# A change to a kernel

A Trainium2 kernel in raw Bass. Each change is traced through the code before it is run; then its result is given, and at the end why.

## The inputs

From the reference program:

~~~python
D_MODEL = 1024
BATCH = 1
SEQ = 256
DEPTH = 1
HEAD_DIM = 64
N_HEADS_TOTAL = D_MODEL // HEAD_DIM
N_HEADS_MOBA = N_HEADS_TOTAL // 2
N_HEADS_SWA = N_HEADS_TOTAL - N_HEADS_MOBA
N_KV_SWA = 2
GQA_GROUP = N_HEADS_SWA // N_KV_SWA
MIX_WIDTH = N_HEADS_TOTAL * HEAD_DIM
MOBA_BLOCK = 256
MOBA_TOPK = 3
MOBA_QCHUNK = 16
SWA_WINDOW = 128
N_BUCKETS = 32
MAX_DISTANCE = 128
D_FF = 4 * D_MODEL
EPS = 1e-6
W_A = N_HEADS_MOBA * HEAD_DIM
W_QB = N_HEADS_SWA * HEAD_DIM
W_KVB = N_KV_SWA * HEAD_DIM
D_IN = 3 * W_A + W_QB + 2 * W_KVB
MLSTM_HEADS = 4
MLSTM_DH = 128
MLSTM_W = MLSTM_HEADS * MLSTM_DH
MLSTM_CHUNK = 128
CONV_W = 5
N_MGATES = 4 * MLSTM_HEADS
DIFF_HEADS = 4
DIFF_DH = 64
DIFF_DV = 2 * DIFF_DH
DIFF_QK_W = DIFF_HEADS * 2 * DIFF_DH
DIFF_W = DIFF_HEADS * DIFF_DV
Q_BLOCK = 128
OFF_MQ = 0
OFF_MK = OFF_MQ + MLSTM_W
OFF_MV = OFF_MK + MLSTM_W
OFF_MO = OFF_MV + MLSTM_W
OFF_MG = OFF_MO + MLSTM_W
OFF_DQ = OFF_MG + N_MGATES
OFF_DK = OFF_DQ + DIFF_QK_W
N_BRANCH = 2
def setup_inputs(seed=0):
    out = dict(first_inputs(seed))
    for name, value in second_inputs(seed + 1).items():
        if name != "x":
            out[name + "_2"] = value
    return out
def setup_inputs(seed=0):
    import zlib
    import numpy as np
    out = dict(_drawn_inputs(seed))
    spreads = {}
    factors = {'sinks': 6.57,
     'b1': 4.704,
     'b2': 8.0,
     'norm_mix_g_2': 6.773,
     'conv_b_2': 8.0,
     'mlstm_norm_g_2': 8.0,
     'diff_lam_2': 5.033,
     'diff_norm_g_2': 8.0,
     'norm_ffn_g_2': 8.0,
     'norm_f_g_2': 5.704}
    for name, (base, spread) in spreads.items():
        noise = np.random.default_rng([zlib.crc32(name.encode()), seed]).standard_normal(out[name].shape)
        drawn = base * np.exp(spread * noise) if base else spread * noise
        out[name] = __import__('jax').numpy.asarray(drawn.astype(out[name].dtype))
    for name, factor in factors.items():
        out[name] = (out[name] * factor).astype(out[name].dtype)
    return out
~~~

## The kernel

This version passes the check below. Parts that the changes do not touch are left out, as marked.

~~~python
from contextlib import ExitStack
import math
import numpy as np
import concourse.bass as bass
from concourse import mybir
ALU = mybir.AluOpType
ACT = mybir.ActivationFunctionType
AX_X = mybir.AxisListType.X
F32 = mybir.dt.float32
BF16 = mybir.dt.bfloat16
F32R = mybir.dt.float32r
P = 128
S = 256
D = 1024
NT = S // P
KD = D // P
HD = 64
# ... lines 18 to 23 left out
EXPERTS = 16
CAP = 32
# ... lines 26 to 35 left out
PRELUDE = N_ADA0 + N_WIN + N_ADA12 + N_WOUT + N_W1 + N_W2 + N_MIX2 + N_GATES2 + N_UP + N_WOUT2
UNIT = 4 * SLOT
# ... lines 38 to 41 left out
GROUP = 4
# ... lines 43 to 63 left out
C_SLOTROW = C_IDENT + P
# ... lines 65 to 71 left out
B_CONVW, B_CONVB, B_NMIX, B_NFFN, B_MLN, B_DNG, B_ROWS = 0, 40, 48, 56, 64, 68, 69
# ... lines 73 to 86 left out
    half = BUCKETS // 2
# ... lines 88 to 93 left out
def build_program(nc, A, out, bias_scratch):
    with ExitStack() as ctx:
        def sb(name, shape, dt=F32):
            return ctx.enter_context(nc.sbuf_tensor(name, shape, dt))
        def sems(text):
            return [ctx.enter_context(nc.semaphore(n)) for n in text.split()]
# ... lines 100 to 102 left out
        ARENA = 16896
        arena = sb("arena", [P, ARENA])
        arena_at = nc.sbuf_base - 4 * ARENA
# ... lines 106 to 112 left out
        slotrow = const[:, C_SLOTROW:C_SLOTROW + CAP]
# ... lines 114 to 118 left out
        xres = sb("xres", [P, NT, D])
        xres_at = nc.sbuf_base - 4 * NT * D
        hT = sb("hT", [P, KD, S])
        hT_at = nc.sbuf_base - 4 * KD * S
        ybuf = sb("ybuf", [P, NT, D])
        work = sb("work", [P, NT, D])
        cols = sb("cols", [P, A_ROWS + B_ROWS])
        colA = cols[:, 0:A_ROWS]
        colB = cols[:, A_ROWS:A_ROWS + B_ROWS]
        ones = sb("ones", [P, P])
        stats = sb("stats", [P, 7, 6])
# ... lines 130 to 134 left out
        crep_at = nc.sbuf_base - 4 * 2 * 256
# ... lines 136 to 143 left out
        router = sb("router", [P, KD, EXPERTS])
# ... lines 145 to 169 left out
        att_logits = hT[:, :, :].rearrange("p k s -> p (k s)")[:, 0:1536].rearrange("p (b h n) -> p b h n", b=2, h=2)
        probs = work[:, :, :].rearrange("p t d -> p (t d)")[:, 0:1536].rearrange("p (b h n) -> p b h n", b=2, h=2)
# ... lines 172 to 185 left out
        mv = view(16768, 16, 2)
        bn6 = view(16800, 16, 6)
        wg = view(9760, KD, 100)
        mixin = ybuf
        hA = nc.alloc_sbuf_tensor_at("hA", [P, 2, MH, S], F32R, offset=hT_at)
        mixT = mixin[:, :, :].rearrange("p t d -> p (t d)").rearrange("p (k s) -> p k s", k=KD)
# ... lines 192 to 197 stand in the diff
        weighted = nc.alloc_sbuf_tensor_at("weighted", [P, 2, NT, 4, CAP], F32, offset=const_at + 4 * C_KEEPF)
        top_rows = nc.alloc_sbuf_tensor_at("top_rows", [P, 3, S], F32, offset=const_at + 4 * C_ONEHOT)
        left = top_rows[0:EXPERTS, 0:2, :]
        taken = top_rows[0:EXPERTS, 2, :]
        router_s = mgate[:, :, :].rearrange("p k n -> p (k n)")
        aff = router_s[:, 0:32].rearrange("p (t e) -> p t e", t=NT)
        rankc = router_s[:, 32:64].rearrange("p (t e) -> p t e", t=NT)
        best8 = router_s[0:EXPERTS, 64:96].rearrange("p (n m) -> p n m", n=4)
        aff_s = router_s[:, 96:104]
# ... lines 207 to 210 left out
        sixth = [ahead[:, c * D:(c + 1) * D] for c in range(4)] + [ahead_y[:, 0:D], ahead_y[:, D:2 * D], ahead_x, ahead_c]
        expert_rows = nc.alloc_sbuf_tensor_at("expert_rows", [P, 4, 512], F32, offset=xres_at)
        silu, hid, ye = expert_rows[:, 0, :], expert_rows[:, 1, :], expert_rows[:, 3, :]
        hidT = expert_rows[:, 2, :].rearrange("p (c j t) -> p c j t", c=4, j=4)
        PS = ctx.enter_context(nc.psum_tensor("PS", [P, 8, 512], F32))
# ... lines 216 to 221 left out
        (slots_used, ident_in, consts_in, c_in, x_in, rows_in, rows_in_pool, late_in, mg_in, ones_set, cols_turned, cols_set, bias_rows, bias_row_set,
# ... lines 223 to 246 left out
        (logit16, negmax16, exp16, aff_set, aff_rows, best_set, left_set, taken_set, rank_set, rank_cols, sel_set, sel_rest_set,
         weighted_set, seeded, gathered, xe_out) = sems(
# ... lines 249 to 252 left out
        ahead_loaded, ahead_x_loaded, ahead_c_loaded, fourth_factor, fourth_normed, wout2_first, final_set, out_stored = sems("ahead_loaded ahead_x_loaded ahead_c_loaded fourth_factor fourth_normed wout2_first final_set out_stored")
        squared, root_set = sems("squared root_set")
        N1, POST1, N2, POST2, N3, N4, NLAST = range(7)
# ... lines 256 to 259 left out
        normed, turned = sems("normed turned")
        placed = sems("placed_dve placed_act")
        act_rounded, act_split = sems("act_rounded act_split")
        att_rounded, att_split, ff_split = sems("att_rounded att_split ff_split")
        T1, T2, T3, TBRANCH, T4 = range(5)
# ... lines 265 to 277 left out
        def round_slot(eng, g):
            n = SPLIT.index(g)
            arrived(eng, g)
            if n >= 2:
                eng.wait_ge(slots_used, used(SPLIT[n - 2]))
            for piece in pieces():
                nc.scalar.activation(halves(g, 0)[:, piece], slot(g)[:, piece], ACT.Copy).then_inc(slot_rounded, 1)
# ... lines 285 to 291 left out
        def after(g, k=2):
# ... lines 293 to 299 left out
        def halved(u):
            return u in (APART + 1, EXPERTS * UNITS_EACH - 1)
        def second_of(u):
            return 16 * sum(halved(unit_of(n)) for n in range(fill_of(u) % BUFFERS, fill_of(u) + 1, BUFFERS))
        def everywhere(row, n):
            return bass.AP(row.tensor, row.offset, [[0, P], [1, n]])
        class Chain:
            def __init__(self, eng, sem):
                self.eng, self.sem, self.n = eng, sem, 0
            def __call__(self, instruction):
                self.n += 1
                instruction.then_inc(self.sem, 1)
                self.eng.wait_ge(self.sem, self.n)
# ... lines 313 to 318 stand in the diff
        w1, w2 = by_rows(A["w1"][0]), by_rows(A["w2"][0])
        w_in2, w_out2 = by_rows(A["w_in_2"][0]), by_rows(A["w_out_2"][0])
        up_a, up_b = by_rows(A["w_up_a_2"][0]), by_rows(A["w_up_b_2"][0])
        def k8(g):
            return slot(g).rearrange("p (k n) -> p k n", k=KD)
        def k4(g):
# ... lines 325 to 339 left out
        for half in range(2):
# ... lines 341 to 360 left out
        def _(sp):
            sp.dma_start(xres[:, :, :], A["x"][0].rearrange("(t p) d -> p t d", p=P)).then_inc(x_in, 16)
            down = A["w_down_e_2"][0].rearrange("e (q p c) n -> e q p (c n)", q=2, p=P)
            gate_up = [A[n][0].rearrange("e (p h k) n -> e h p (k n)", p=P, h=2) for n in ("w_gate_e_2", "w_up_e_2")]
            for g, (dst, src) in enumerate(loads):
# ... lines 366 to 368 left out
                if g == G_GATES2 + 4:
                    sp.dma_start(ahead[:, :], down[0, 1][:, 0:4 * D]).then_inc(ahead_loaded, 16)
# ... lines 371 to 376 left out
                if g == G_WIN + 8:
                    sp.dma_start(router[:, :, :], A["w_router_2"][0].rearrange("(k p) e -> p k e", p=P)).then_inc(late_in, 16)
                    sp.dma_start(gain_rows[:, :], A["norm_ffn_g_2"][0].rearrange("(p k) -> p k", p=P)).then_inc(late_in, 16)
                    sp.dma_start(mgate[:, :, :], w_in2[:, :, GATE0:GATE0 + 16]).then_inc(mg_in, 16)
                if g == G_ADA12 + 2:
# ... lines 382 to 385 left out
                    sp.dma_start(b2bc, everywhere(A["b2"], D)).then_inc(late_in, 16)
                    sp.dma_start(G1, everywhere(A["norm_gains"][0, 1], D)).then_inc(late_in, 16)
                    sp.dma_start(G2, everywhere(A["norm_gains"][0, 3], D)).then_inc(late_in, 16)
                if g >= RING_P:
                    if g - RING_P in SPLIT:
                        split_done(sp, g - RING_P)
                    else:
                        sp.wait_ge(slots_used, used(g - RING_P))
                sp.dma_start(dst(g), src).then_inc(loaded[g % RING_P], 16)
            for u in range(1, EXPERTS * UNITS_EACH):
                e, kind, n = u // UNITS_EACH, u % UNITS_EACH, fill_of(u)
                b = n % BUFFERS
                if u == 1:
                    sp.wait_ge(mixed, 2)
                    sp.dma_start(ahead_y, down[0, 1][:, 4 * D:6 * D]).then_inc(ahead_loaded, 16)
                if u == 2:
                    split_done(sp, PRELUDE - 3)
                if u == 3:
                    sp.wait_ge(slots_used, PRELUDE)
                if u == APART:
                    sp.wait_ge(logit16, 1)
                    sp.dma_start(ahead_x, down[0, 1][:, 6 * D:7 * D]).then_inc(ahead_x_loaded, 16)
                    sp.wait_ge(rank_cols, 1)
                    sp.dma_start(ahead_c, down[0, 1][:, 7 * D:8 * D]).then_inc(ahead_c_loaded, 16)
# ... lines 410 to 416 left out
                if u == EXPERTS * UNITS_EACH - 1:
                    sp.dma_start(expert_ring[:, FILL[b], 0:4 * D], src[:, 0:4 * D]).then_inc(unit_loaded[b], 16)
                    sp.wait_ge(pairs_used, 2 * unit_of(n - BUFFERS) + 2)
                    for sem, first, last in zip(tail_loaded, (4, 6, 7), (6, 7, 8)):
                        part = slice(first * D, last * D)
                        sp.dma_start(expert_ring[:, FILL[b], part], src[:, part]).then_inc(sem, 16)
                    continue
                for half, sem in enumerate((unit_loaded[b], second_loaded[b])):
                    part = slice(half * UNIT // 2, (half + 1) * UNIT // 2)
                    if half == 1:
                        sp.wait_ge(pairs_used, 2 * unit_of(n - BUFFERS) + 2)
                    sp.dma_start(expert_ring[:, FILL[b], part], src[:, part]).then_inc(sem, 16)
            for t in range(NT):
                for half in range(2):
                    c = slice(512 * half, 512 * (half + 1))
                    sp.wait_ge(final_set, 2 * t + half + 1)
                    sp.dma_start(out[0, t * P:(t + 1) * P, c], work[:, t, c]).then_inc(out_stored, 16)
            sp.wait_ge(out_stored, 16 * 2 * NT)
        @block.tensor
        def _(pe):
            def turn(out_, in_, n=P):
                return nc.tensor.transpose(out_, in_, ident[0:n, 0:n])
# ... lines 439 to 463 left out
            def weights_still(g, bank):
                w = parts(g, KD)
                for m in range(2):
                    mm = channels_out(PS[:, bank, m * S:(m + 1) * S], w, slice(m * P, (m + 1) * P), hR, ALL_K)
                mm.then_inc(slots_used, 1)
            def keep_awake(bank, times):
                for _ in range(times):
                    nc.tensor.matmul(PS[:, bank, 0:S], ident, dist[:, 0:S], start=True, stop=True)
# ... lines 472 to 474 left out
            def raw_channels(g, bank, t):
                for m in range(2):
                    for k in range(KD):
                        mm = nc.tensor.matmul(PS[:, bank, m * S + t * P:m * S + (t + 1) * P],
                                              k8(g)[:, k, m * P:(m + 1) * P], hT[:, k, t * P:(t + 1) * P],
                                              start=(k == 0), stop=(k == KD - 1))
                return mm
            def tokens_still(g, half, bank):
                for t in range(NT):
                    mm = tokens_half(g, half, PS[:, bank + t, :], t)
                mm.then_inc(slots_used, 1)
            def turn_tile(n, src, base, t):
                pe.wait_ge(normed, 2 * n + t + 1)
# ... lines 488 to 495 stand in the diff
                        mm.then_inc(turned, 1)
            def turn_tiles(n, src, base):
                for t in range(NT):
                    turn_tile(n, src, base, t)
            def ada(g, k, bank):
                arrived(pe, g)
                for j in range(4):
                    mm = nc.tensor.matmul(PS[32 * j:32 * j + 32, bank, :], crep[:, k, :],
                                          slot(g)[:, 512 * j:512 * (j + 1)], start=(k == 0), stop=(k == 7),
                                          tile_position=(0, 32 * j))
                mm.then_inc(slots_used, 1)
            def turn_mod(r, bank):
                for q in range(4):
                    mm = turn(PS[:, bank, q * P:(q + 1) * P], modrow[:, r, q * P:(q + 1) * P])
                mm.then_inc(mod_turned, 1)
            pe.wait_ge(crep_set, 1)
            for k in range(8):
                ada(G_ADA0 + k, k, 2)
                if k == 2:
                    pe.wait_ge(ident_in, 16)
                    turn_tiles(T1, work, 4)
                if k == 5:
# ... lines 518 to 520 left out
                    turn(PS[:, 0, A_ROWS:A_ROWS + B_ROWS], rowsB[:, :], B_ROWS).then_inc(cols_turned, 1)
# ... lines 522 to 526 left out
            for t in range(NT):
                pe.wait_ge(placed[0], 2 * T1 + t + 1)
                pe.wait_ge(placed[1], 2 * T1 + t + 1)
# ... lines 530 to 532 left out
            mm.then_inc(slots_used, 1)
            pe.wait_ge(act_split, 2 * T1 + 2)
            for i in range(N_WIN):
# ... lines 536 to 550 left out
                else:
# ... lines 552 to 555 left out
                    mm.then_inc(slots_used, 1)
# ... lines 557 to 578 left out
            def turn_pair(p):
# ... lines 580 to 582 left out
                for h in range(2):
# ... lines 584 to 586 left out
                    turn(PS[:, 2 + h, S:S + P], pr[:, P:S]).then_inc(probs_turned, 1)
# ... lines 588 to 625 left out
            for i in range(2):
                wout(i, 0)
                wout(i, 1).then_inc(slots_used, 1)
# ... lines 629 to 631 left out
            wout(2, 1).then_inc(slots_used, 1)
            wout(3, 1).then_inc(slots_used, 1)
# ... lines 634 to 641 left out
            pe.wait_ge(placed[0], 2 * T2 + 1)
            pe.wait_ge(placed[1], 2 * T2 + 1)
# ... lines 644 to 646 left out
            pe.wait_ge(placed[0], 2 * T2 + 2)
            pe.wait_ge(placed[1], 2 * T2 + 2)
            raw_channels(G_MLP, 0, 1).then_inc(slots_used, 1)
# ... lines 650 to 659 left out
            for half in range(2):
# ... lines 661 to 666 left out
                for i in these:
                    if i < N_W2 - 2:
# ... lines 669 to 671 left out
                        mm.then_inc(slots_used, 1)
# ... lines 673 to 675 left out
            mlp_out(N_W2 - 2, 1, 1).then_inc(slots_used, 1)
            mlp_out(N_W2 - 1, 1, 1).then_inc(slots_used, 1)
            for t in range(NT):
# ... lines 679 to 682 left out
                pe.wait_ge(placed[0], 2 * T3 + t + 1)
                pe.wait_ge(placed[1], 2 * T3 + t + 1)
# ... lines 685 to 691 left out
            mm.then_inc(slots_used, 1)
# ... lines 693 to 767 left out
            def turn_branch(br, bank):
                for t in range(NT):
                    if br == 0:
                        pe.wait_ge(normed, 2 * TBRANCH + t + 1)
# ... lines 772 to 775 left out
                    mm.then_inc(turned, 1)
            def project(i):
# ... lines 778 to 781 left out
                mm.then_inc(slots_used, 1)
# ... lines 783 to 789 left out
            last_gates(1).then_inc(slots_used, 1)
# ... lines 791 to 802 left out
            def seed(t):
                pe.wait_ge(mixed, t + 1)
                for half in range(2):
                    mm = nc.tensor.matmul(PS[:, 4 + 2 * t + half, :], ident, xres[:, t, 512 * half:512 * (half + 1)],
                                          start=True, stop=False, skip_group_check=True)
                mm.then_inc(seeded, 1)
            def wout2(i, t):
                return tokens_half(G_WOUT2 + i, i % 2, PS[:, 4 + 2 * t + i // 2, :], t, seeded=True)
            seed(0)
            pe.wait_ge(act_split, 2 * TMIXED + 1)
            wout2(0, 0)
            seed(1)
            wout2(0, 1).then_inc(slots_used, 1)
# ... lines 816 to 836 stand in the diff
                mm = turn(PS[0:EXPERTS, 1, t * P:(t + 1) * P], aff[:, t, :])
            mm.then_inc(aff_rows, 1)
            keep_awake(3, 10)
            pe.wait_ge(rank_set, 1)
            for t in range(NT):
                mm = turn(PS[:, 0, 32 + t * EXPERTS:32 + (t + 1) * EXPERTS], taken[:, t * P:(t + 1) * P], EXPERTS)
            mm.then_inc(rank_cols, 1)
            def gather(group, ks=range(KD)):
                if group == 0:
                    pe.wait_ge(sel_set, 1)
                else:
                    pe.wait_ge(sel_rest_set, 1)
                for k in ks:
                    o = PS[:, 2 + k // 4, (k % 4) * P:(k % 4 + 1) * P]
                    for t in range(NT):
                        mm = nc.tensor.matmul(o, work[:, t, k::KD], sel[t][:, GROUP * group:GROUP * (group + 1), :]
# ... lines 853 to 868 stand in the diff
                    u = UNITS_EACH * e + kind
                    for r in range(4):
                        if r % 2 == 0:
                            unit_arrived(u, r // 2)
                        k = 4 * (kind % 2) + r
                        w = expert_ring[:, FILL[fill_of(u) % BUFFERS], r * SLOT:(r + 1) * SLOT]\
                            .rearrange("p (q n h c) -> p q h n c", q=2, n=P, h=2)
                        for j in range(4):
                            mm = nc.tensor.matmul(PS[32 * j:32 * j + 32, kind // 2, :], xeT[:, e // GROUP % 2, k, own],
                                                  w[:, j // 2, j % 2, :, :], start=(k == 0), stop=(k == KD - 1),
# ... lines 879 to 881 left out
                if e % GROUP == GROUP - 1 and e + 1 < EXPERTS:
                    gather(e // GROUP + 1)
                    pe.wait_ge(xe_out, 2 * (e // GROUP + 2))
                pe.wait_ge(hid_set, e + 1)
                for c in range(4):
                    mm = turn(PS[:, 2, c * P:(c + 1) * P], hid[:, c::4])
# ... lines 888 to 917 left out
                for t in range(NT):
                    for half in range(2):
                        mm = nc.tensor.matmul(PS[:, 4 + 2 * t + half, :], selx[64 * half:64 * half + 64, t * P:(t + 1) * P],
                                              ye[64 * half:64 * half + 64, :], start=False, stop=False,
                                              skip_group_check=True, tile_position=(64 * half, 0))
                    mm.then_inc((scattered_first, scattered)[t], 1)
        @block.vector
        def _(dve):
            V = nc.vector
            then = Chain(dve, dve_chain)
# ... lines 928 to 931 left out
            def norm_tile(n, t, src=xres):
                V.tensor_scalar(work[:, t, :], src[:, t, :], factor(n, t), None, ALU.mult).then_inc(normed, 1)
# ... lines 934 to 936 left out
            def place_tile(n, base, dst, scale, shift, t):
                dve.wait_ge(turned, 4 * n + 2 * t + 1)
                for k in range(4):
                    o, i = dst[:, k, t * P:(t + 1) * P], PS[:, base + 2 * t, k * P:(k + 1) * P]
                    if shift is None:
                        last = V.tensor_scalar(o, i, scale(k), None, ALU.mult)
                    else:
                        last = V.tensor_scalar(o, i, scale(k), shift(k), ALU.mult, ALU.add)
                last.then_inc(placed[0], 1)
            def place(n, base, dst, scale, shift):
                for t in range(NT):
                    place_tile(n, base, dst, scale, shift, t)
            def residue_tile(n, src, t):
                tile = slice(t * P, (t + 1) * P)
                dve.wait_ge(act_rounded, 2 * n + t + 1)
                V.tensor_tensor(hR[:, 1, :, tile], src[:, :, tile], hR[:, 0, :, tile], ALU.subtract).then_inc(act_split, 1)
# ... lines 953 to 959 left out
            V.tensor_copy(crep[:, :, :], cact[:, :].unsqueeze(2).to_broadcast([P, KD, 32])).then_inc(crep_set, 1)
# ... lines 961 to 975 left out
            dve.wait_ge(slots_used, used(G_ADA0 + 7))
# ... lines 977 to 984 left out
            for i in range(N_WIN):
# ... lines 986 to 993 left out
                dve.wait_ge(slots_used, used(G_WIN + (5 if i == 4 else i)))
# ... lines 995 to 1005 left out
            def att_residue(pair):
                dve.wait_ge(att_rounded, pair + 1)
                V.tensor_tensor(hR[:, 1, pair, :], PS[:, 4 + pair % 2, 0:S], hR[:, 0, pair, :], ALU.subtract)\
                    .then_inc(att_split, 1)
            dve.wait_ge(late_in, 16 * 7)
            then(V.tensor_tensor(lambc[:, 0, :], lambc[:, 0, :], lambc[:, 1, :], ALU.mult))
# ... lines 1012 to 1017 stand in the diff
            for p in range(HEADS // 2 + 3):
                if p < HEADS // 2:
                    s = att_s[:, 2 * p:2 * p + 2, :]
                    L = att_logits[:, p % 2, :, :]
                    dve.wait_ge(scored, p + 1)
# ... lines 1023 to 1027 left out
                    V.tensor_reduce(s[:, :, 0], L[:, :, 0:S], AX_X, ALU.max, negate=True)
                    last = V.tensor_reduce(s[:, :, 1], L[:, :, S:384], AX_X, ALU.max, negate=True)
                    if p >= 4:
                        then(last)
                        last = V.tensor_tensor(s[:, :, 0:2], s[:, :, 0:2], sinkneg[:, 2 * p - 8:2 * p - 6].unsqueeze(2)
                                               .to_broadcast([P, 2, 2]), ALU.min)
                    last.then_inc(negmax_set, 1)
                if 1 <= p <= HEADS // 2:
# ... lines 1036 to 1045 left out
                    if g == 4:
                        dve.wait_ge(slots_used, used(G_ADA12 + 7))
# ... lines 1048 to 1050 left out
            dve.wait_ge(slots_used, used(G_ADA12 + 15))
# ... lines 1052 to 1078 left out
            def first_sum(t):
                dve.wait_ge(squared, root_of(POST1, t))
                V.tensor_tensor(ybuf[:, t, 512:D], PS[:, t, :], G1[:, 512:D], ALU.mult).then_inc(y1_gained, 1)
                r = factor(POST1, t)
                dve.wait_ge(y1_gained, t + 2)
                V.scalar_tensor_tensor(xres[:, t, :], ybuf[:, t, :], r, xres[:, t, :], ALU.mult, ALU.add).then_inc(x1_set, 1)
# ... lines 1085 to 1096 left out
            for half in range(2):
                for i in range(half * MLP_HALF, (half + 1) * MLP_HALF):
                    dve.wait_ge(slots_used, used(g_w1(i)))
# ... lines 1100 to 1109 left out
                    V.tensor_tensor(fR[:, 1, c:c + 2, :].rearrange("p m s -> p (m s)"), square[:, i % 2, :],
                                    fR[:, 0, c:c + 2, :].rearrange("p m s -> p (m s)"), ALU.subtract).then_inc(ff_split, 1)
# ... lines 1112 to 1115 left out
            def second_sum(t):
                for c in range(2):
# ... lines 1118 to 1122 left out
                    V.tensor_tensor(work[:, t, half], PS[:, 4 + 2 * t + c, :], G2[:, half], ALU.mult).then_inc(y2_gained, 1)
                r = factor(POST2, t)
                dve.wait_ge(y2_gained, 2 * t + 2)
                V.scalar_tensor_tensor(xres[:, t, :], work[:, t, :], r, xres[:, t, :], ALU.mult, ALU.add).then_inc(x2_set, 1)
# ... lines 1127 to 1165 left out
            for i in range(N_MIX2):
# ... lines 1167 to 1176 left out
                dve.wait_ge(slots_used, used(G_MIX2 + (i + 1 if i in MIX_TOKENS else i)))
# ... lines 1178 to 1269 left out
            for u in range(2 * MH + 1):
# ... lines 1271 to 1277 left out
                if u == MH + 2:
                    dve.wait_ge(osig_set, 1)
                    for t in range(NT):
                        dve.wait_ge(first_centred, t + 1)
                        V.tensor_tensor(work[:, t, 0:MW], work[:, t, 0:MW], vo[:, t, MW:2 * MW], ALU.mult).then_inc(normed, 1)
# ... lines 1283 to 1296 left out
                if u == 2 * MH - 1:
                    dve.wait_ge(first_rounded, 1)
                    V.tensor_tensor(hA[:, 1, :, :], mixT[:, 0:MH, :], hA[:, 0, :, :], ALU.subtract).then_inc(first_split, 1)
# ... lines 1300 to 1308 left out
            dve.wait_ge(turned, 4 * TBRANCH + 3)
            for k in range(4, KD):
                last = V.tensor_scalar(mixT[:, k, 0:P], PS[:, 6, (k - 4) * P:(k - 3) * P], colB[:, B_DNG:B_DNG + 1], None, ALU.mult)
            last.then_inc(placed[0], 2)
            for t in range(NT):
                tile = slice(t * P, (t + 1) * P)
                dve.wait_ge(act_rounded, 2 * TBRANCH + t + 1)
                V.tensor_tensor(hR[:, 1, 4:8, tile], mixT[:, 4:8, tile], hR[:, 0, 4:8, tile], ALU.subtract).then_inc(act_split, 1)
            residue_slot(dve, V, G_UP + 2)
            hflat = hT[:, :, :].rearrange("p k s -> p (k s)")
            yflat = mixT.rearrange("p k s -> p (k s)")
            for i in range(N_UP):
                br, half = i // 2, i % 2
                part = slice(1024 * half, 1024 * (half + 1))
                dve.wait_ge(slots_used, used(G_UP + i))
# ... lines 1324 to 1328 left out
                last = V.tensor_tensor((yflat[:, part], work[:, half, :])[br], ps, gate, ALU.mult)
                if br == 1:
                    then(last)
                    V.tensor_tensor(hflat[:, part], yflat[:, part], work[:, half, :], ALU.add).then_inc(mixed, 1)
                if i < 2:
                    residue_slot(dve, V, (G_UP + 3, G_WOUT2)[i])
            for half in range(2):
                ks = slice(4 * half, 4 * half + 4)
                dve.wait_ge(act_rounded, 2 * TMIXED + half + 1)
# ... lines 1338 to 1357 stand in the diff
                V.max(best8[:, n, :], rows).then_inc(best_set, 1)
                dve.wait_ge(best_set, n + 1)
                V.match_replace(left[:, n % 2, :], best8[:, n, :], rows, -1.0).then_inc(left_set, 1)
                dve.wait_ge(left_set, n + 1)
            V.tensor_scalar(taken, left[:, 1, :], 0.0, None, ALU.is_lt).then_inc(taken_set, 1)
            dve.wait_ge(taken_set, 1)
            V.tensor_tensor_scan(left[:, 0, :], taken, taken, 0.0, ALU.add, ALU.max).then_inc(taken_set, 1)
# ... lines 1365 to 1371 stand in the diff
                    dve.wait_ge(gathered, 2 * group + part + 1)
                    ks = slice(4 * part, 4 * part + 4)
                    V.tensor_tensor(xeT[:, group % 2, ks, :], PS[:, 2 + part, :].rearrange("p (k n) -> p k n", k=4),
                                    gain_rows[:, ks].unsqueeze(2).to_broadcast([P, 4, GROUP * CAP]), ALU.mult)\
                        .then_inc(xe_out, 1)
            dve.wait_ge(rank_cols, 1)
            for t in range(NT):
                last = choose(t, 0, GROUP, PS[:, 0, 32 + t * EXPERTS:32 + t * EXPERTS + GROUP])
            last.then_inc(sel_set, 1)
            V.tensor_copy(rankc[:, :, :], PS[:, 0, 32:64].rearrange("p (t e) -> p t e", t=NT)).then_inc(taken_set, 1)
            gather_out(0)
            dve.wait_ge(taken_set, 3)
            for t in range(NT):
                last = choose(t, GROUP, EXPERTS, rankc[:, t, GROUP:])
            last.then_inc(sel_rest_set, 1)
            dve.wait_ge(sel_rest_set, 1)
            dve.wait_ge(sel_set, 1)
            for e in range(EXPERTS):
                for t in range(NT):
                    last = V.tensor_scalar(weighted[:, e % 2, t, :, :],
                                           sel[t][:, e, :].unsqueeze(1).to_broadcast([P, 4, CAP]),
                                           aff[:, t, e:e + 1], None, ALU.mult)
                last.then_inc(weighted_set, 1)
                dve.wait_ge(pairs_used, 2 * (UNITS_EACH * e + 4))
                dve.wait_ge(silu_set, e + 1)
                V.tensor_tensor(hid[:, :], silu[:, :], PS[:, 1, :], ALU.mult).then_inc(hid_set, 1)
                if e % GROUP == GROUP - 1 and e + 1 < EXPERTS:
                    gather_out(e // GROUP + 1)
                dve.wait_ge(hid_turned, e + 1)
                V.tensor_copy(hidT[:, :, :, :].rearrange("p c j t -> p (c j t)"), PS[:, 2, :]).then_inc(hidT_set, 1)
            dve.wait_ge(gfinal_in, 16)
            for t in range(NT):
                last_x = PS[:, 4 + 2 * t:6 + 2 * t, :].rearrange("p b n -> p (b n)")
                r = factor(NLAST, t)
                for c in (slice(0, 512), slice(512, D)):
                    V.scalar_tensor_tensor(work[:, t, c], last_x[:, c], r, gfinal[:, c], ALU.mult, ALU.mult)\
                        .then_inc(final_set, 1)
        @block.scalar
        def _(act):
            N = nc.scalar
            then = Chain(act, act_chain)
# ... lines 1413 to 1415 left out
            for at, n, name in ((B_CONVB, 8, "conv_b_2"), (B_NMIX, 8, "norm_mix_g_2"),
                                (B_NFFN, 8, "norm_ffn_g_2"), (B_MLN, 4, "mlstm_norm_g_2"), (B_DNG, 1, "diff_norm_g_2")):
                act.dma_start(rowsB[at:at + n, :], A[name][0].rearrange("(c p) -> c p", p=P)).then_inc(rows_in, 16)
            def root(n, t, src, junk):
                N.activation(junk[:, t, :], src[:, t, :], ACT.Square, accum_out=stats[:, n, t:t + 1]).then_inc(squared, 1)
# ... lines 1421 to 1423 left out
            def half_square(n, t, src):
                at = 2 * (POST1, POST2, N4).index(n)
                N.activation((ybuf if n == POST2 else work)[:, t, 0:512], src, ACT.Square, accum_out=half_sq[:, t, at:at + 1]).then_inc(half_squared, 1)
                act.wait_ge(half_squared, at + t + 1)
                N.activation(half_sq[:, t, at + 1:at + 2], half_sq[:, t, at:at + 1], ACT.Identity, scale=1.0 / D,
                             bias=eps[:, :]).then_inc(half_biased, 1)
            def root_rest(n, t, src):
                at = 2 * (POST1, POST2, N4).index(n)
                N.activation((ybuf if n == POST2 else work)[:, t, 512:D], src, ACT.Square, accum_out=stats[:, n, t:t + 1]).then_inc(squared, 1)
                act.wait_ge(half_biased, at + t + 1)
                act.wait_ge(squared, root_of(n, t))
                N.activation(stats[:, n, 2 + t:3 + t], stats[:, n, t:t + 1], ACT.Sqrt, scale=1.0 / D,
                             bias=half_sq[:, t, at + 1:at + 2]).then_inc(root_set, 1)
# ... lines 1437 to 1443 left out
            def place_tile(n, base, dst, scale, shift, t):
                tile = slice(t * P, (t + 1) * P)
                act.wait_ge(turned, 4 * n + 2 * t + 2)
                for k in range(4, KD):
                    last = N.activation(dst[:, k, tile], PS[:, base + 2 * t + 1, (k - 4) * P:(k - 3) * P], ACT.Identity,
                                        scale=scale(k), bias=(0.0 if shift is None else shift(k)))
                last.then_inc(placed[1], 1)
            def round_tile(n, dst, t):
                tile = slice(t * P, (t + 1) * P)
                act.wait_ge(placed[0], 2 * n + t + 1)
                act.wait_ge(placed[1], 2 * n + t + 1)
                N.activation(hR[:, 0, :, tile], dst[:, :, tile], ACT.Copy).then_inc(act_rounded, 1)
            def place(n, base, dst, scale, shift, split=True):
                for t in range(NT):
                    place_tile(n, base, dst, scale, shift, t)
                    if split:
                        round_tile(n, dst, t)
# ... lines 1461 to 1472 left out
            for i in range(N_WIN):
# ... lines 1474 to 1477 left out
                act.wait_ge(slots_used, used(G_WIN + i))
                if i == 5:
                    N.activation(v1[:, 1, 0:512], PS[:, 1, :], ACT.Copy).then_inc(win_out[1], 1)
# ... lines 1481 to 1488 left out
            act.dma_start(ybuf[:, 0, :], everywhere(bg[2 * D:3 * D], D)).then_inc(bg_in, 16)
            act.dma_start(ybuf[:, 1, :], everywhere(bg[5 * D:6 * D], D)).then_inc(bg_in, 16)
            act.wait_ge(lam_dots, 1)
            N.activation(lam[:, 2:4], lam[:, 0:2], ACT.Exp).then_inc(lam_exps, 1)
            for p in range(HEADS // 2 + 2):
# ... lines 1494 to 1513 left out
                if p >= 2:
                    pair = p - 2
                    act.wait_ge(weighed, pair + 1)
                    N.activation(hR[:, 0, pair, :], PS[:, 4 + pair % 2, 0:S], ACT.Copy).then_inc(att_rounded, 1)
# ... lines 1518 to 1522 left out
            act.wait_ge(slots_used, used(G_WOUT + 1))
# ... lines 1524 to 1529 left out
            act.wait_ge(slots_used, used(G_WOUT + 3))
# ... lines 1531 to 1564 left out
            act.wait_ge(slots_used, used(G_MIX2 - 1))
# ... lines 1566 to 1573 left out
            for i in range(N_MIX2):
# ... lines 1575 to 1582 left out
                act.wait_ge(slots_used, used(G_MIX2 + i))
# ... lines 1584 to 1596 left out
                N.activation(dst, src, ACT.Copy).then_inc(mix_out[1], 1)
                R = rows2[0:36, :, :]
                if i == 1:
                    act.wait_ge(gate_rows_set, 1)
                    then(N.activation(R[:, 2, :], R[:, 2, :], ACT.Exp))
                    N.activation(R[:, 2, :], R[:, 2, :], ACT.Ln, bias=1.0).then_inc(gate_ln, 1)
                if i == 5:
                    act.wait_ge(gate_m, 2)
                    N.activation(R[:, 7, :], R[:, 7, :], ACT.Exp, scale=-1.0).then_inc(gate_em, 1)
            round_slot(act, G_MIX2 + N_MIX2 + 1)
            def unit_exps(u):
# ... lines 1608 to 1611 left out
                else:
                    for n in range(4):
                        last = N.activation(E[:, n * S:(n + 1) * S], E[:, n * S:(n + 1) * S], ACT.Exp,
                                            scale=HD ** -0.5, bias=s[:, n:n + 1], accum_out=s[:, 4 + n:5 + n])
# ... lines 1616 to 1620 left out
            for u in range(2 * MH + 1):
                if u >= 1:
# ... lines 1623 to 1625 left out
                    N.activation(combT[:, :, :].rearrange("p j s -> p (j s)"), PS[:, 4, :], ACT.Copy).then_inc(unit_T, 1)
# ... lines 1627 to 1637 left out
                if u == 2 * MH - 1:
                    for t in range(NT):
                        act.wait_ge(turned, 4 * TBRANCH + t + 1)
                        for k in range(MH):
                            last = N.activation(mixT[:, k, t * P:(t + 1) * P], PS[:, t, k * P:(k + 1) * P], ACT.Identity,
                                                scale=colB[:, B_MLN + k:B_MLN + k + 1])
                        last.then_inc(first_placed, 1)
                    act.wait_ge(first_placed, 2)
                    N.activation(hA[:, 0, :, :], mixT[:, 0:MH, :], ACT.Copy).then_inc(first_rounded, 1)
                if u + 1 < 2 * MH:
                    unit_exps(u + 1)
                if u < 2 * MH:
                    round_slot(act, G_GATES2 + u + 2)
                    act.wait_ge(slots_used, used(G_GATES2 + u))
# ... lines 1652 to 1663 left out
            act.wait_ge(turned, 4 * TBRANCH + 4)
            for k in range(4, KD):
                last = N.activation(mixT[:, k, P:S], PS[:, 7, (k - 4) * P:(k - 3) * P], ACT.Identity, scale=colB[:, B_DNG:B_DNG + 1])
            last.then_inc(placed[1], 2)
            for t in range(NT):
                tile = slice(t * P, (t + 1) * P)
                act.wait_ge(placed[t], 2 * TBRANCH + 2)
                N.activation(hR[:, 0, 4:8, tile], mixT[:, 4:8, tile], ACT.Copy).then_inc(act_rounded, 1)
# ... lines 1672 to 1678 left out
            for half in range(2):
                ks = slice(4 * half, 4 * half + 4)
                act.wait_ge(mixed, half + 1)
                if half == 1:
                    act.wait_ge(slots_used, used(G_UP + N_UP - 1))
                N.activation(hR[:, 0, ks, :], hT[:, ks, :], ACT.Copy).then_inc(act_rounded, 1)
# ... lines 1685 to 1708 stand in the diff
                act.wait_ge(pairs_used, 2 * (UNITS_EACH * e + 2))
                if e == 0:
                    act.wait_ge(seeded, 2)
                N.activation(silu[:, :], PS[:, 0, :], ACT.Silu).then_inc(silu_set, 1)
                if e == EXPERTS - GROUP:
                    act.wait_ge(gathered, 2 * EXPERTS // GROUP)
                    act.dma_start(gfinal, everywhere(A["norm_f_g_2"], D)).then_inc(gfinal_in, 16)
                act.wait_ge(selx_turned, e + 1)
                N.activation(selx[:, :], PS[:, 0, 0:S], ACT.Copy).then_inc(selx_ready, 1)
                act.wait_ge(pairs_used, 2 * (UNITS_EACH * e + 6))
                N.activation(ye[:, :], PS[:, 3, :], ACT.Copy).then_inc(ye_set, 1)
            expect(ACT.Sqrt)
            for t in range(NT):
                act.wait_ge((scattered_first, scattered)[t], EXPERTS)
                N.activation(ybuf[:, 1, :], PS[:, 4 + 2 * t:6 + 2 * t, :].rearrange("p b n -> p (b n)"), ACT.Square,
                             accum_out=stats[:, NLAST, t:t + 1]).then_inc(squared, 1)
                act.wait_ge(squared, 2 * NLAST + t + 1)
                N.activation(stats[:, NLAST, 2 + t:3 + t], stats[:, NLAST, t:t + 1], ACT.Sqrt, scale=1.0 / D,
                             bias=eps[:, :]).then_inc(root_set, 1)
        @block.gpsimd
        def _(pool):
            G = nc.gpsimd
            then = Chain(pool, pool_chain)
# ... lines 1732 to 1774 left out
~~~

## The check

Each version is built for the chip and then run in the instruction-level simulator with its race detector on. The run must end, and the outputs must be finite and agree with the reference within bounds. A version can fail by a data race, a semaphore race, a deadlock, NaN or inf, wrong values, a read of memory that it has not written, or a refusal by the build. The simulator fills memory that was never written with NaN and refuses most reads of bytes that still belong to an earlier tile.

## Change 1, to the kernel above

~~~diff
--- before.py
+++ after.py
@@ -192,6 +192,10 @@
         mvt = mv.rearrange("p (t u) c -> p t u c", t=NT)
         b6t = bn6.rearrange("p (t u) c -> p t u c", t=NT)
         UP_BANK = (2, 0, 4, 6)
+        token_hi = nc.alloc_sbuf_tensor_at("token_hi", [P, NT, 4, P], F32R, offset=xres_at)
+        token_lo = nc.alloc_sbuf_tensor_at("token_lo", [P, NT, 4, P], F32R, offset=hT_at)
+        picked = [nc.alloc_sbuf_tensor_at("picked0", [P, GROUP, CAP], F32R, offset=arena_at + 4 * 16384),
+                  nc.alloc_sbuf_tensor_at("picked1", [P, GROUP, CAP], F32R, offset=crep_at)]
         xeT = nc.alloc_sbuf_tensor_at("xeT", [P, 2, KD, GROUP * CAP], F32, offset=hT_at)
         sel = [nc.alloc_sbuf_tensor_at("sel0", [P, EXPERTS, CAP], F32, offset=arena_at + 4 * 16384),
                nc.alloc_sbuf_tensor_at("sel1", [P, EXPERTS, CAP], F32, offset=crep_at)]
@@ -313,6 +317,8 @@
         def qk_chunks(chunk):
             v = qkT[:, chunk:chunk + 2, :].rearrange("p m (t s) -> p (m t) s", t=NT)
             return v if chunk in (4, 6) else v[:, :, ::-1]
+        def by_eighth(tokens):
+            return tokens.rearrange("p (q k) -> p k q", k=KD)
         def by_rows(w):
             return w.rearrange("(k p) n -> p k n", p=P)
         w_in, w_out, w_ada = by_rows(A["w_in"][0]), by_rows(A["w_out"][0]), A["w_ada"][0]
@@ -488,8 +494,6 @@
                 if n == TBRANCH:
                     pe.wait_ge(diff_normed, t + 1)
                 for k in range(KD):
-                    if n == T4 and k == 4:
-                        pe.wait_ge(fourth_normed, t + 1)
                     mm = turn(PS[:, base + 2 * t + k // 4, (k % 4) * P:(k % 4 + 1) * P],
                               src[:, t, k * P:(k + 1) * P])
                     if k % 4 == 3:
@@ -816,21 +820,34 @@
             pe.wait_ge(act_split, 2 * TMIXED + 2)
             wout2(1, 0)
             wout2(1, 1).then_inc(slots_used, 1)
+            def turn_half(t, half, bank):
+                for k in range(4):
+                    mm = turn(PS[:, bank, k * P:(k + 1) * P], xres[:, t, 512 * half + k * P:512 * half + (k + 1) * P])
+                mm.then_inc(turned, 1)
+            def token_logits(t, ks):
+                for k in ks:
+                    mm = nc.tensor.matmul(PS[:, 0, t * EXPERTS:(t + 1) * EXPERTS], hT[:, k, t * P:(t + 1) * P],
+                                          router[:, k, :], start=(k == 0), stop=(k == KD - 1), skip_group_check=True)
+                return mm
             wout2(2, 0)
+            pe.wait_ge(fourth_normed, 1)
+            turn_half(0, 0, 0)
             wout2(3, 0).then_inc(wout2_first, 1)
+            pe.wait_ge(fourth_normed, 2)
+            turn_half(1, 0, 1)
             wout2(2, 1).then_inc(slots_used, 1)
+            pe.wait_ge(normed, 2 * T4 + 1)
+            turn_half(0, 1, 2)
             wout2(3, 1).then_inc(slots_used, 1)
-            for t in range(NT):
-                turn_tile(T4, work, 0, t)
-                if t == 0:
-                    keep_awake(2, 4)
-            for t in range(NT):
-                pe.wait_ge(placed[0], 2 * T4 + t + 1)
-                pe.wait_ge(placed[1], 2 * T4 + t + 1)
-                for k in range(KD):
-                    mm = nc.tensor.matmul(PS[:, 0, t * EXPERTS:(t + 1) * EXPERTS], hT[:, k, t * P:(t + 1) * P],
-                                          router[:, k, :], start=(k == 0), stop=(k == KD - 1))
-            mm.then_inc(logit16, 1)
+            pe.wait_ge(fourth_factor, 1)
+            pe.wait_ge(placed[0], 2 * T4 + 3)
+            token_logits(0, range(KD))
+            token_logits(1, range(KD // 2))
+            pe.wait_ge(normed, 2 * T4 + 2)
+            turn_half(1, 1, 3)
+            keep_awake(2, 2)
+            pe.wait_ge(placed[0], 2 * T4 + 4)
+            token_logits(1, range(KD // 2, KD)).then_inc(logit16, 1)
             keep_awake(3, 3)
             pe.wait_ge(aff_set, 1)
             for t in range(NT):
@@ -853,16 +870,27 @@
                                               .rearrange("p e c -> p (e c)"), start=(t == 0), stop=(t == NT - 1))
                     if k % 4 == 3:
                         mm.then_inc(gathered, 1)
+            def first_gather():
+                pe.wait_ge(sel_set, 1)
+                pe.wait_ge(fourth_factor, 5)
+                for k in range(KD // 2):
+                    for t in range(NT):
+                        for part in (token_hi, token_lo):
+                            mm = nc.tensor.matmul(PS[:, 2, k * P:(k + 1) * P], part[:, t, k, :],
+                                                  picked[t][:, :, :].rearrange("p e c -> p (e c)"),
+                                                  start=(t == 0 and part is token_hi), stop=(t == NT - 1 and part is token_lo))
+                mm.then_inc(gathered, 1)
             def unit_arrived(u, half):
                 if half == 0:
                     pe.wait_ge(unit_loaded[fill_of(u) % BUFFERS], first_of(u))
                 elif halved(u):
                     pe.wait_ge(second_loaded[fill_of(u) % BUFFERS], second_of(u))
-            gather(0, range(KD // 2))
+            first_gather()
             for e in range(EXPERTS):
                 own = slice(CAP * (e % GROUP), CAP * (e % GROUP + 1))
                 for kind in range(4):
                     if e == 0 and kind == 1:
+                        pe.wait_ge(fourth_normed, 7)
                         gather(0, range(KD // 2, KD))
                     if e % GROUP == 0 and kind < 2:
                         pe.wait_ge(xe_out, 2 * (e // GROUP) + kind + 1)
@@ -1012,6 +1040,8 @@
             then(V.tensor_tensor(lambc[:, 2, :], lambc[:, 2, :], lambc[:, 3, :], ALU.mult))
             V.tensor_reduce(lam[:, 0:1], lambc[:, 0, :], AX_X, ALU.add)
             V.tensor_reduce(lam[:, 1:2], lambc[:, 2, :], AX_X, ALU.add).then_inc(lam_dots, 1)
+            V.tensor_tensor(router[:, :, :], router[:, :, :], colB[:, B_NFFN:B_NFFN + KD].unsqueeze(2)
+                            .to_broadcast([P, KD, EXPERTS]), ALU.mult).then_inc(fourth_factor, 1)
             dve.wait_ge(bias_copied, 1)
             V.tensor_scalar(sinkneg[:, :], sinkbc[:, :], -1.0, None, ALU.mult).then_inc(sink_turned, 1)
             dve.wait_ge(sink_turned, 1)
@@ -1338,20 +1368,41 @@
                 V.tensor_tensor(hR[:, 1, ks, :], hT[:, ks, :], hR[:, 0, ks, :], ALU.subtract).then_inc(act_split, 1)
             for i in range(1, N_WOUT2):
                 residue_slot(dve, V, G_WOUT2 + i)
-            for t in range(NT):
+            def place_half(n, t, half, bank):
+                dve.wait_ge(turned, 4 * T4 + n + 1)
+                V.tensor_copy(hT[:, 4 * half:4 * half + 4, t * P:(t + 1) * P], PS[:, bank, :].rearrange("p (k s) -> p k s", k=4))\
+                    .then_inc(placed[0], 1)
+            def second_tokens(t):
+                V.tensor_copy(xres[:, t, 512:D], PS[:, 5 + 2 * t, :]).then_inc(normed, 1)
+            def token_factor(t):
                 dve.wait_ge(root_set, root_of(N4, t))
                 V.reciprocal(stats[:, N4, 4 + t:5 + t], stats[:, N4, 2 + t:3 + t]).then_inc(fourth_factor, 1)
-                dve.wait_ge(fourth_factor, t + 1)
-                V.tensor_scalar(work[:, t, 0:512], PS[:, 4 + 2 * t, :], stats[:, N4, 4 + t:5 + t], None, ALU.mult).then_inc(normed, 1)
-                place_tile(T4, 0, hT, lambda k: colB[:, B_NFFN + k:B_NFFN + k + 1], None, t)
+            def token_rest(t):
+                dve.wait_ge(fourth_normed, 4 + 2 * t)
+                V.tensor_tensor(token_lo[:, t, :, :], by_eighth(work[:, t, :])[:, 0:4, :], token_hi[:, t, :, :], ALU.subtract)\
+                    .then_inc(fourth_factor, 1)
+            dve.wait_ge(seeded, 2)
+            place_half(0, 0, 0, 0)
+            dve.wait_ge(wout2_first, 1)
+            second_tokens(0)
+            place_half(1, 1, 0, 1)
+            token_factor(0)
+            place_half(2, 0, 1, 2)
+            dve.wait_ge(slots_used, PRELUDE)
+            second_tokens(1)
+            place_half(3, 1, 1, 3)
+            token_factor(1)
             dve.wait_ge(logit16, 1)
-            V.tensor_reduce(aff_s[:, 0:2], PS[:, 0, 0:32].rearrange("p (t e) -> p t e", t=NT), AX_X, ALU.max, negate=True)\
-                .then_inc(negmax16, 1)
+            then(V.tensor_reduce(aff_s[:, 0:2], PS[:, 0, 0:32].rearrange("p (t e) -> p t e", t=NT), AX_X, ALU.max, negate=True))
+            dve.wait_ge(fourth_factor, 3)
+            V.tensor_tensor(aff_s[:, 0:2], aff_s[:, 0:2], stats[:, N4, 4:6], ALU.mult).then_inc(negmax16, 1)
+            token_rest(0)
             dve.wait_ge(exp16, 1)
             then(V.reciprocal(aff_s[:, 4:6], aff_s[:, 2:4]))
             for t in range(NT):
                 last = V.tensor_scalar(aff[:, t, :], aff[:, t, :], aff_s[:, 4 + t:5 + t], None, ALU.mult)
             last.then_inc(aff_set, 1)
+            token_rest(1)
             dve.wait_ge(aff_rows, 1)
             for n in range(4):
                 rows = PS[0:EXPERTS, 1, 0:S] if n == 0 else left[:, (n + 1) % 2, :]
@@ -1365,7 +1416,7 @@
             dve.wait_ge(taken_set, 2)
             V.tensor_tensor(taken, taken, left[:, 0, :], ALU.mult).then_inc(rank_set, 1)
             def choose(t, e0, e1, rank):
-                return V.tensor_tensor(sel[t][:, e0:e1, :], slotrow.unsqueeze(1).to_broadcast([P, e1 - e0, CAP]),
+                return V.tensor_tensor((picked[t] if e0 == 0 else sel[t])[:, e0:e1, :], slotrow.unsqueeze(1).to_broadcast([P, e1 - e0, CAP]),
                                        rank.unsqueeze(2).to_broadcast([P, e1 - e0, CAP]), ALU.is_equal)
             def gather_out(group):
                 for part in range(2):
@@ -1685,24 +1736,37 @@
             for g in range(G_WOUT2 + 1, G_WOUT2 + N_WOUT2):
                 round_slot(act, g)
             expect(ACT.Sqrt)
+            act.wait_ge(seeded, 2)
             act.wait_ge(slots_used, used(G_WOUT2 + 1))
             for t in range(NT):
+                N.activation(xres[:, t, 0:512], PS[:, 4 + 2 * t, :], ACT.Copy).then_inc(fourth_normed, 1)
+            for t in range(NT):
                 half_square(N4, t, PS[:, 4 + 2 * t, :])
-            for t in range(NT):
-                if t == 0:
-                    act.wait_ge(wout2_first, 1)
-                else:
-                    act.wait_ge(slots_used, PRELUDE)
-                root_rest(N4, t, PS[:, 5 + 2 * t, :])
-                act.wait_ge(fourth_factor, t + 1)
-                N.activation(work[:, t, 512:D], PS[:, 5 + 2 * t, :], ACT.Copy, scale=stats[:, N4, 4 + t:5 + t]).then_inc(fourth_normed, 1)
-            place(T4, 0, hT, lambda k: colB[:, B_NFFN + k:B_NFFN + k + 1], None, split=False)
+            def normalise(t, eighths):
+                N.activation(by_eighth(work[:, t, :])[:, eighths, :], by_eighth(xres[:, t, :])[:, eighths, :], ACT.Copy,
+                             scale=stats[:, N4, 4 + t:5 + t]).then_inc(fourth_normed, 1)
+            def token_round(t):
+                N.activation(token_hi[:, t, :, :], by_eighth(work[:, t, :])[:, 0:4, :], ACT.Copy).then_inc(fourth_normed, 1)
+            act.wait_ge(normed, 2 * T4 + 1)
+            root_rest(N4, 0, xres[:, 0, 512:D])
+            act.wait_ge(fourth_factor, 2)
+            act.wait_ge(fourth_normed, 2)
+            normalise(0, slice(0, KD))
+            act.wait_ge(fourth_normed, 3)
+            act.wait_ge(turned, 4 * T4 + 3)
+            token_round(0)
+            act.wait_ge(normed, 2 * T4 + 2)
+            root_rest(N4, 1, xres[:, 1, 512:D])
             expect(ACT.Exp)
             act.wait_ge(negmax16, 1)
             for t in range(NT):
                 last = N.activation(aff[:, t, :], PS[:, 0, t * EXPERTS:(t + 1) * EXPERTS], ACT.Exp,
-                                    bias=aff_s[:, t:t + 1], accum_out=aff_s[:, 2 + t:3 + t])
+                                    scale=stats[:, N4, 4 + t:5 + t], bias=aff_s[:, t:t + 1], accum_out=aff_s[:, 2 + t:3 + t])
             last.then_inc(exp16, 1)
+            normalise(1, slice(0, 4))
+            act.wait_ge(fourth_normed, 5)
+            token_round(1)
+            normalise(1, slice(4, KD))
             act.wait_ge(exp16, 1)
             expect(ACT.Silu)
             for e in range(EXPERTS):
~~~

### Trace

1. The diff, hunk by hunk.
 - Names: `token_hi` (F32R, floats 0..1023 of `xres`), `token_lo` (F32R, floats 0..1023 of `hT`), and `picked` at the bases of `sel0`/`sel1`.
 - `by_eighth`: a strided view of 1024 columns.
 - `turn_tile`: its T4 wait is dropped.
 - PE: `turn_half` into banks 0, 1, 2, 3; `token_logits` into bank 0; interleaved with `wout2`.
 - PE: `first_gather` into bank 2, and a wait for `fourth_normed` 7.
 - DVE, early: `router` is multiplied by `colB` gains, `fourth_factor` +1.
 - DVE, late: `place_half`, `second_tokens`, `token_factor`, `token_rest`; the negated maximum is scaled.
 - DVE: `choose` writes `picked` for group 0.
 - ACT: copies to `xres`, squares, `normalise`, `token_round`; Exp gets a per-partition scale.

2. Semaphore counts. T4 = 4, so `normed` starts at 8, `placed[0]` at 8 and `turned` at 16. `second_tokens` takes `normed` to 9 and 10. The turns give 17 (t0 half 0), 18 (t1 half 0), 19 (t0 half 1), 20 (t1 half 1). `place_half(n, ...)` waits for 17+n and takes (t,half,bank) = (0,0,0), (1,0,?). The calls read `place_half(1, 1, 0, 1)` and `place_half(2, 0, 1, 2)`, so t1 half 0 is in bank 1 and t0 half 1 in bank 2, agreeing with the turns. `placed[0]` goes 9..12.
 `fourth_factor`, all on DVE: router 1, factors 2 and 3, rests 4 and 5. `fourth_normed`, all on ACT: copies 1 and 2, normalise(0) 3, round(0) 4, normalise(1, 0:4) 5, round(1) 6, normalise(1, 4:8) 7. `token_rest(t)` waits for 4 and 6. PE waits for 5 and 7. Each matches its producer.

3. Can the engines wait in a circle? ACT copies after `seeded` 2 and `wout2(1, 1)`; PE reached both before needing `fourth_normed` 1. PE turns (17), finishes `wout2_first`, turns (18), then `wout2(2, 1)`. DVE places 17, sees `wout2_first`, issues `normed` 9, places 18. ACT meets `normed` 9, takes the root; DVE gives factor 2. PE meets 9, turns (19), runs `wout2(3, 1)`, reaching PRELUDE. DVE places 19 (`placed` 11), then `normed` 10. PE has 11, runs logits, meets 10, turns (20), DVE places it (12), PE signals `logit16`. ACT needs 19 for `token_round(0)` and 10 for the second root, both available. DVE's `token_factor(1)` needs that root, then `negmax16`, and `token_rest(0)` needs 4, already issued. Exp, then round(1) on ACT frees `token_rest(1)`. No cycle.

4. PSUM banks. ACT copies and squares banks 4 and 6, complete once `wout2(1, *)` ended; PE's `wout2` then writes 5 and 7 only. DVE reads bank 5 after `wout2_first`, and bank 7 after PRELUDE. ACT's later squares read `xres`, not banks 5 or 7. Do the new turns overwrite undrained banks 0..3? The first two UP outputs were in those banks; `seed(1)` waits for `mixed` 2, after the DVE products. Logits enter bank 0 only after `placed` 11, which covers placements 1 to 3. `keep_awake(2, 2)` also follows 11, while DVE may read bank 3. `keep_awake(3, 3)` follows 12. No bank collision.

5. Accumulation bits. The Trainium skill's PSUM page states that a first matmul clears the whole bank's bits on the 32-partition quadrants that it writes. In bank 0 the t=1 start comes after all eight t=0 matmuls, so nothing of t=0 is still to be added. Between t=1 k=3 and k=4 only banks 3 and 2 are written. The second half therefore adds correctly, and `skip_group_check` is set. In `first_gather` each 128-column region gets four matmuls (hi, lo for t=0, then hi, lo for t=1) with start only on the first, before the next region opens. Closed.

6. `xres` reuse. The writes by ACT and DVE follow `seeded` 2, when PE has read both tiles as F32. Is `token_hi` written over live tokens? `token_hi[:,0]` is floats 0..511, i.e. `xres[:,0,0:512]`; its readers are turn 17 and `normalise(0)`, and ACT waits for `fourth_normed` 3 and `turned` 19. `token_hi[:,1]` is `xres[:,0,512:1024]`; its readers are turn 19, `root_rest(0)` (awaited through `squared`) and `normalise(0)`. `xres[:,1]` is not covered, and `normalise(1)` reads it later. `silu` overwrites row 0 after `pairs_used` 4, which follows PE's whole first gather; `hid` overwrites row 1 after `silu_set`. `hidT` and `ye` overlap `xres[:,1]`; both follow the PE wait for 7. Closed.

7. `hT` reuse. `place_half` writes `hT` after DVE's own last residue and after `act_rounded`, so ACT is done with it; `wout2` is handed rounded parts through `act_split`, though the body of `tokens_half` is left out. `token_lo` covers `hT` k=0..3, read by the logits; DVE waited for `logit16` first. `xeT[:,0,0:4]` covers floats 0..511, written after `gathered` 1, i.e. after all first-gather reads. Part 1, floats 512..1023, follows `gathered` 2. The address of `ahead_x` is left out. It is loaded after `logit16`; all of `xres` becomes expert rows, so the wait fits the upper half of `hT`, which `token_lo` does not touch, but the printed lines do not decide it.

8. `work`. The junk squares write `work[:,t]`; `root_rest` waits for `half_biased` and `squared`, so all of it has landed before `normalise`. Every column is rewritten: all eighths for t=0, 0:4 and 4:8 for t=1. `token_round(1)` and `token_rest(1)` read only eighths 0..3. The remaining gather reads `work[:, t, k::KD]` for k=4..7 after 7. Closed.

9. Same-engine dependencies. The Trainium skill warns that DVE's drain does not make a read-after-write safe. The scaled maximum follows `then(...)`, and `fourth_factor` 3 covers both reciprocals. ACT's Exp scale is covered through `negmax16`; normalise(0)'s scale through factor 2; its `xres` first halves through `fourth_normed` 2. `token_round` waits for 3 and 5. All closed.

10. `picked` against `sel`. Group 0 is e 0..3, 32 each, at the same base and row order, 4-byte elements, so `sel[t][:, 0:4]` read as F32 finds the same bytes. Values 0 and 1 are unchanged by F32R rounding. `choose(t, GROUP, EXPERTS, ...)` fills the rest. `weighted` waits for both semaphores. Closed.

11. Arithmetic. The gain moves from `hT` to `router`: both use channel k·128+p (`colB` is "(c p)", router "(k p)"). The token factor moves to Exp's scale, and is positive, so -max(raw)·factor is the correct bias. `by_eighth` gives column 8q+k, the same as `k::KD`, and `gain_rows` "(p k)" still matches. hi+lo times 0/1 preserves tokens to near fp32. Values hold.

12. Router's early scale. It follows `dve.wait_ge(late_in, 16 * 7)`. Five `late_in` loads are printed, router's first; lines 382 to 385 are left out, so whether the total is seven is not visible. The `colB` write is left out too; its transpose is issued in the first ada loop, far earlier. PE waits for `fourth_factor` 1 before reading. No printed line contradicts it.

13. Operands. ACT and DVE write 4-byte types; the PE outputs are fp32; each DVE op has at most one PSUM input. ACT takes a per-partition scale with Copy as before, and partition starts are all 0.

14. No fault is found. The riskiest access is `token_hi` over live `xres`, closed by `act.wait_ge(turned, 4 * T4 + 3)` with `act.wait_ge(fourth_normed, 3)`. What remains open is the unseen count of `late_in` and the place of `ahead_x`. The forecast is a pass.

Verdict before the run: it passes the check (chance of passing: 85 in 100).

### Result

The version read memory that it had not written, or went out of bounds.

~~~text
RuntimeError: Attempt to read data for sbuf tensor sel0_60 (id: 45) accessed memory that's potentially conflicting with
  - picked0_57 (line 197, 
~~~

## Trying a fix

Step 10 treated `picked` and `sel` as interchangeable because their bytes agree; the message, cut after "line 197,", refuses exactly that read: `sel0_60` over `picked0_57`. Group 0 needs its own F32 copy in `sel`, and `picked` needs bytes outside it, for both tiles.

~~~diff
--- before.py
+++ after.py
@@ -195,6 +195,6 @@
         token_hi = nc.alloc_sbuf_tensor_at("token_hi", [P, NT, 4, P], F32R, offset=xres_at)
         token_lo = nc.alloc_sbuf_tensor_at("token_lo", [P, NT, 4, P], F32R, offset=hT_at)
-        picked = [nc.alloc_sbuf_tensor_at("picked0", [P, GROUP, CAP], F32R, offset=arena_at + 4 * 16384),
-                  nc.alloc_sbuf_tensor_at("picked1", [P, GROUP, CAP], F32R, offset=crep_at)]
+        picked = [nc.alloc_sbuf_tensor_at("picked0", [P, GROUP, CAP], F32R, offset=const_at + 4 * C_KEEPF),
+                  nc.alloc_sbuf_tensor_at("picked1", [P, GROUP, CAP], F32R, offset=const_at + 4 * (C_KEEPF + GROUP * CAP))]
         xeT = nc.alloc_sbuf_tensor_at("xeT", [P, 2, KD, GROUP * CAP], F32, offset=hT_at)
         sel = [nc.alloc_sbuf_tensor_at("sel0", [P, EXPERTS, CAP], F32, offset=arena_at + 4 * 16384),
@@ -861,5 +861,5 @@
             def gather(group, ks=range(KD)):
                 if group == 0:
-                    pe.wait_ge(sel_set, 1)
+                    pe.wait_ge(sel_set, 2)
                 else:
                     pe.wait_ge(sel_rest_set, 1)
@@ -1416,6 +1416,6 @@
             dve.wait_ge(taken_set, 2)
             V.tensor_tensor(taken, taken, left[:, 0, :], ALU.mult).then_inc(rank_set, 1)
-            def choose(t, e0, e1, rank):
-                return V.tensor_tensor((picked[t] if e0 == 0 else sel[t])[:, e0:e1, :], slotrow.unsqueeze(1).to_broadcast([P, e1 - e0, CAP]),
+            def choose(dst, e0, e1, rank):
+                return V.tensor_tensor(dst[:, e0:e1, :], slotrow.unsqueeze(1).to_broadcast([P, e1 - e0, CAP]),
                                        rank.unsqueeze(2).to_broadcast([P, e1 - e0, CAP]), ALU.is_equal)
             def gather_out(group):
@@ -1428,5 +1428,8 @@
             dve.wait_ge(rank_cols, 1)
             for t in range(NT):
-                last = choose(t, 0, GROUP, PS[:, 0, 32 + t * EXPERTS:32 + t * EXPERTS + GROUP])
+                last = choose(picked[t], 0, GROUP, PS[:, 0, 32 + t * EXPERTS:32 + t * EXPERTS + GROUP])
+            last.then_inc(sel_set, 1)
+            for t in range(NT):
+                last = choose(sel[t], 0, GROUP, PS[:, 0, 32 + t * EXPERTS:32 + t * EXPERTS + GROUP])
             last.then_inc(sel_set, 1)
             V.tensor_copy(rankc[:, :, :], PS[:, 0, 32:64].rearrange("p (t e) -> p t e", t=NT)).then_inc(taken_set, 1)
@@ -1434,8 +1437,8 @@
             dve.wait_ge(taken_set, 3)
             for t in range(NT):
-                last = choose(t, GROUP, EXPERTS, rankc[:, t, GROUP:])
+                last = choose(sel[t], GROUP, EXPERTS, rankc[:, t, GROUP:])
             last.then_inc(sel_rest_set, 1)
             dve.wait_ge(sel_rest_set, 1)
-            dve.wait_ge(sel_set, 1)
+            dve.wait_ge(sel_set, 2)
             for e in range(EXPERTS):
                 for t in range(NT):
~~~

Every F32 reader now finds bytes written through `sel`: the second gather and `weighted` wait for `sel_set` 2. `picked` fills the 256 floats of `weighted[:, 0]`, overwritten only after `gather_out(0)` has awaited `gathered`. The added choices read bank 0 before `xe_out` 1 lets the experts write it. The layout of `const` is left out: some other user of these floats is the main risk, with a hidden second fault next. Chance of passing: 80 in 100.

The patched version passed the check.

The run bears out that the refusal goes once group 0 is written through `sel` and `picked` lies elsewhere; the patched version was not run on a chip. `picked` and `sel` no longer share bytes, and the split first gather stays. `picked` now shares bytes with `weighted`, which writes them under its own name before they are read under it. By the code the readers of `sel` get the same values 0 and 1 in both versions, so the patch satisfies the check and mends nothing that a chip would be seen to get wrong. The price is two more `choose` instructions ahead of `gather_out(0)` and a later count for the second gather. That no left-out line needs the `C_KEEPF` floats this early was a guess, which the pass supports without printing it.

## Why change 1 failed

The rule comes from the message and the stated check: in most reads, bytes last written under one tensor's name may not be read through another tensor's. Before the change, `choose` wrote every expert through `sel`, and both gathers and `weighted` read through `sel`, so writer and readers shared one name.

By the code, only the checker objects: the values are 0 and 1, and `sel_set` is waited for before the reads. No chip run of the failing version is shown.

The trace in hindsight. Step 10 went wrong: "`sel[t][:, 0:4]` read as F32 finds the same bytes." It proved that addresses and values agree and took that to be enough, though the check section already said that most reads of bytes that still belong to an earlier tile are refused. The printed `choose` line writes `picked[t]` when `e0 == 0`, while `sel[t][:, GROUP * group:GROUP * (group + 1), :]` with `group` 0 and `sel[t][:, e, :]` with `e` 0 to 3 read those bytes as `sel`. Nothing writes them as `sel` in between. That was visible before the run.

Steps 6 and 7 handled the other new aliases, `token_hi` over `xres` and `token_lo` over `hT`. Those are written under their own name before being read under it, and the patched version keeps them. Step 14 therefore named the wrong access as riskiest, and its "No fault is found" and its forecast of a pass were false; its list of open points leaves out the reads of `sel`. Recounting the semaphore values in step 2 and the five printed `late_in` loads in step 12 shows no error.

To carry over. When a change adds a second tensor at an existing tensor's address and moves a write to the new name, list every remaining read of the old name over those bytes. Under this simulator equal addresses and values do not suffice for most reads: the reader needs bytes written under the name by which it reads them.
